# A change to a kernel

A Trainium2 kernel in raw Bass. Each change is traced through the code before it is run; then its result is given, and at the end why.

## The inputs

From the reference program:

~~~python
D_MODEL = 1024
BATCH = 1
SEQ = 1024
DEPTH = 2
DEC_BATCH = 8
DEC_SEQ = 16
PAST_LEN = 128
CHUNK = 64
N_MIXERS = 2
N_A = (DEPTH + 1) // 2
N_B = DEPTH // 2
H_A = 4
DK = D_MODEL // (2 * H_A)
DV = D_MODEL // H_A
QK_W = H_A * DK
V_W = H_A * DV
A_PROJ = 2 * QK_W + 2 * V_W + 2 * H_A
GATE_CAP = 15.0
F_BIAS = 3.0
MLP_CHUNK = 128
G_B = 4
MLP_INNER = 2 * D_MODEL
DG = MLP_INNER // G_B
D_FF = -(-8 * D_MODEL // (3 * 256)) * 256
EPS = 1e-6
kernel_name = 'hybrid_mlstm_chunkmlp_stream_step'
_drawn_inputs = setup_inputs
def setup_inputs(seed: int = 0) -> dict:
    key = jax.random.key(seed)
    ks = jax.random.split(key, 24)
    f32 = jnp.float32
    nrm = lambda k, s, sc: jax.random.normal(k, s, f32) * sc
    a_b_gate = jnp.concatenate([
        nrm(ks[8], (N_A, H_A), 0.1),
        F_BIAS + nrm(ks[9], (N_A, H_A), 0.5)], axis=-1)
    return {
        'x_prompt': nrm(ks[0], (BATCH, SEQ, D_MODEL), 1.0),
        'x_sample': nrm(ks[1], (DEC_BATCH, DEC_SEQ, D_MODEL), 1.0),
        'state_C': nrm(ks[2], (DEC_BATCH, N_A, H_A, DV, DK), 0.1),
        'state_n': nrm(ks[3], (DEC_BATCH, N_A, H_A, DK), 0.5),
        'state_m': nrm(ks[4], (DEC_BATCH, N_A, H_A), 0.5),
        'g_mix': 1.0 + nrm(ks[5], (DEPTH, D_MODEL), 0.02),
        'g_ffn': 1.0 + nrm(ks[6], (DEPTH, D_MODEL), 0.02),
        'g_final': 1.0 + nrm(ks[7], (D_MODEL,), 0.02),
        'a_w_in': nrm(ks[10], (N_A, D_MODEL, A_PROJ), D_MODEL ** -0.5),
        'a_b_gate': a_b_gate,
        'a_g_out': 1.0 + nrm(ks[11], (N_A, V_W), 0.02),
        'a_w_out': nrm(ks[12], (N_A, V_W, D_MODEL), V_W ** -0.5),
        'b_w_in': nrm(ks[13], (N_B, D_MODEL, 2 * MLP_INNER), D_MODEL ** -0.5),
        'b_g_v': 1.0 + nrm(ks[14], (N_B, MLP_INNER), 0.02),
        'b_w_s': nrm(ks[15], (N_B, G_B, MLP_CHUNK, MLP_CHUNK), MLP_CHUNK ** -0.5),
        'b_b_s': 1.0 + nrm(ks[16], (N_B, G_B, MLP_CHUNK), 0.02),
        'b_w_out': nrm(ks[17], (N_B, MLP_INNER, D_MODEL), MLP_INNER ** -0.5),
        'f_w_gu': nrm(ks[18], (DEPTH, D_MODEL, 2 * D_FF), D_MODEL ** -0.5),
        'f_w_down': nrm(ks[19], (DEPTH, D_FF, D_MODEL), D_FF ** -0.5),
    }
def setup_inputs(seed=0):
    import zlib
    import numpy as np
    out = dict(_drawn_inputs(seed))
    spreads = {}
    factors = {'g_ffn': 2.974, 'g_final': 2.865, 'a_g_out': 4.658, 'b_g_v': 2.786, 'b_b_s': 5.418}
    for name, (base, spread) in spreads.items():
        noise = np.random.default_rng([zlib.crc32(name.encode()), seed]).standard_normal(out[name].shape)
        drawn = base * np.exp(spread * noise) if base else spread * noise
        out[name] = __import__('jax').numpy.asarray(drawn.astype(out[name].dtype))
    for name, factor in factors.items():
        out[name] = (out[name] * factor).astype(out[name].dtype)
    return out
~~~

## The kernel

This version passes the check below. Parts that the changes do not touch are left out, as marked.

~~~python
from contextlib import ExitStack
import concourse.bass as bass
import concourse.mybir as mybir
from concourse.alu_op_type import AluOpType as ALU
ACT = mybir.ActivationFunctionType
F32 = mybir.dt.float32
F32R = mybir.dt.float32r
AX_X = mybir.AxisListType.X
P = 128
D = 1024
KD = D // P
SEQ = 1024
DEC_B, DEC_S = 8, 16
NT = (SEQ + DEC_B * DEC_S) // P
NP = SEQ // P
TOK = NT * P
NG = 3
TG = TOK // NG
TPG = NT // NG
H, DK, DV = 4, 128, 256
QK_W, V_W = H * DK, H * DV
A_PROJ = 2 * QK_W + 2 * V_W + 2 * H
CAP = 15.0
INNER = 2 * D
NF = INNER // P
G_B = 4
FPG = NF // G_B
D_FF = 2816
# ... lines 29 to 35 stand in the diff
        self.base = before.end if before else 0
        self.n, self.slots = len(slots), slots
        self.end = self.base + iterations * self.n
        self.back = back
    def count(self, i, u, add=0):
        return i * self.n + (self.base + u + add)
# ... lines 42 to 45 left out
N_FFN = D_FF // (2 * P)
W_GATES = WeightPhase(None, 1, [0], [5])
W_HEADS = WeightPhase(W_GATES, H, [2, 1, 0, 2, 0, 2, 1, 0], [3, 3, 3, 3, 2, 2, 5, 3])
W_FFN0 = WeightPhase(W_HEADS, N_FFN, [2, 1, 0, 2, 1, 0], [3] * 6)
W_BV = WeightPhase(W_FFN0, NF // 4, [2, 1, 0, 1], [3, 2, 3, 2])
W_BU = WeightPhase(W_BV, NF // 4, [2, 1, 0, 1], [3, 2, 3, 2])
W_BO = WeightPhase(W_BU, KD // 2, [2, 0, 2, 0], [2] * 4)
W_FFN1 = WeightPhase(W_BO, N_FFN, [1, 2, 0, 1, 2, 0], [3] * 6)
# ... lines 54 to 64 left out
def build(nc, x_prompt, x_sample, state_C, state_n, state_m, g_mix, g_ffn, g_final,
# ... lines 66 to 69 left out
    with ctx:
        def sb(name, shape, dt=F32, stack=ctx):
            return stack.enter_context(nc.sbuf_tensor(name, shape, dt))
        def sem(name):
            return ctx.enter_context(nc.semaphore(name))
        xT = sb("xT", [P, KD, TOK])
        w_raw = [sb(f"w_raw{r}", [P, KD, P]) for r in range(2)]
        w_hi = [sb(f"w_hi{s}", [P, KD, P], F32R) for s in range(3)]
        w_lo = [sb(f"w_lo{s}", [P, KD, P], F32R) for s in range(3)]
# ... lines 79 to 84 stand in the diff
        with ExitStack() as part:
            xn_hi = sb("xn_hi", [P, KD, TOK], F32R, part)
            xn_lo = sb("xn_lo", [P, KD, TOK], F32R, part)
        with ExitStack() as part:
            x_in = sb("x_in", [P, NT, D], F32, part)
# ... lines 90 to 95 stand in the diff
        with ExitStack() as part:
            def pa(name, shape, dt=F32):
                return sb(name, shape, dt, part)
            sq_a = pa("sq_a", [P, KD, TG])
            ssum_a = pa("ssum_a", [P, TG])
            rstd_a = pa("rstd_a", [P, TG])
# ... lines 102 to 147 left out
        with ExitStack() as part:
            hg_hi = sb("hg_hi", [P, 2, TOK], F32R, part)
            hg_lo = sb("hg_lo", [P, 2, TOK], F32R, part)
# ... lines 151 to 163 stand in the diff
                w_s_in = sb("w_s_in", [P, G_B, P], F32, sub)
            hold_b = sb("hold_b", [P, G_B * P], F32, part)
# ... lines 166 to 178 stand in the diff
        const_ok = sem("const_ok")
        x_loaded = [sem(f"x_loaded{g}") for g in range(NG)]
# ... lines 181 to 183 left out
        raw_loaded = [sem("raw_loaded0"), sem("raw_loaded1")]
# ... lines 185 to 191 stand in the diff
        gt_mm, gt_act, gt_scaled, gt_tr, gate_pe, gate_dve, gate_act = (
# ... lines 193 to 199 left out
        wd_mm, wd_add = sem("wd_mm"), sem("wd_add")
        c_loaded, n_loaded, c_stored = sem("c_loaded"), sem("n_loaded"), sem("c_stored")
# ... lines 202 to 213 stand in the diff
        ln_stat, ln_root, ln_done = sem("ln_stat"), sem("ln_root"), sem("ln_done")
# ... lines 215 to 217 left out
        bu_mm, bu_gelu, bu_gate, bu_bias = sem("bu_mm"), sem("bu_gelu"), sem("bu_gate"), sem("bu_bias")
        ps_hi, ps_lo, ps_in = sem("ps_hi"), sem("ps_lo"), sem("ps_in")
        bo_mm, bo_add = sem("bo_mm"), sem("bo_add")
        yt_pe, yt_act, yt_dve = sem("yt_pe"), sem("yt_act"), sem("yt_dve")
        block = ctx.enter_context(nc.Block())
        def tok(t, g):
            return t[..., g * TG:(g + 1) * TG]
        def tiles(ap):
            return ap.rearrange("p (c t) -> p c t", c=TPG)
        @block.sync
        def _(sp):
            for g in range(NG):
                for c in range(TPG * g, TPG * g + TPG):
                    src = x_prompt[0, c * P:(c + 1) * P, :] if c < NP else x_sample.rearrange("b s d -> (b s) d")
# ... lines 232 to 239 left out
            def load(phase, i, u, src, width=P):
# ... lines 241 to 243 left out
                dst = w_raw[r][:, :, 0:width]
                if len(src.shape) == 2:
                    dst = w_raw[r][:, :, :].rearrange("p k n -> p (k n)")
# ... lines 247 to 261 left out
            with sp.Fori(0, H) as h:
# ... lines 263 to 277 left out
                sp.dma_start(n_prompt[0, 0].rearrange("h (d o) -> h d o", o=1)[bass.ds(h, 1)]
                             .rearrange("a d o -> (a d) o"), c_out[:, 2, 0:1]).then_inc(c_stored, 16)
                sp.wait_ge(t_dve, h * N_DVE + taken(ticket("un")))
                for j in range(2):
                    sp.dma_start(c_to[bass.ds(h, 1), j].rearrange("o v b d -> (o v) b d"), c_nat[:, j, :, :])\
                        .then_inc(c_stored, 16)
                sp.dma_start(n_to[bass.ds(h, 1)].rearrange("o b d -> (o b) d"), n_nat[:, :]).then_inc(c_stored, 16)
            def ffn(layer, phase):
                gu = f_w_gu[layer].rearrange("(k p) n -> p k n", p=P)
                down = f_w_down[layer].rearrange("(k p) n -> k p n", p=P)
                with sp.Fori(0, N_FFN) as i:
                    for c in range(2):
                        load(phase, i, 2 * c, gu[:, :, bass.ds(i * (2 * P) + c * P, P)])
                        load(phase, i, 2 * c + 1, gu[:, :, bass.ds(i * (2 * P) + (D_FF + c * P), P)])
                    for c in range(2):
                        load(phase, i, 4 + c, down[bass.ds(i * 2 + c, 1)].rearrange("o p n -> (o p) n"))
            ffn(0, W_FFN0)
            b_in = b_w_in[0].rearrange("(k p) n -> p k n", p=P)
# ... lines 296 to 302 stand in the diff
                             b_w_s[0, :, 0:DEC_S, 0:DEC_S].rearrange("g t s -> t g s")).then_inc(b_loaded, 16)
            sp.wait_ge(bw_copied, 2)
            def load_gain(q):
                if q >= 2:
                    sp.wait_ge(row_stored[q % 2], 16)
                sp.dma_start(row_buf[q % 2], b_g_v[0:1, q * RQ:(q + 1) * RQ].to_broadcast([P, RQ]))\
                    .then_inc(gv_loaded[q % 2], 16)
            def store_rows(q):
                sp.wait_ge(gv_done, q + 1)
# ... lines 312 to 330 left out
            for c in range(NT):
                sp.wait_ge(yt_act, c + 1)
                sp.wait_ge(yt_dve, c + 1)
                dst = y_prompt[0, c * P:(c + 1) * P, :] if c < NP else y_sample.rearrange("b s d -> (b s) d")
# ... lines 335 to 338 left out
        def _(pool):
            n = 0
            def link(ins):
                nonlocal n
                n += 1
                ins.then_inc(pool_step, 1)
                pool.wait_ge(pool_step, n)
            nc.gpsimd.memset(w_raw[0][:, :, :], 0.0).then_inc(raw_clear, 1)
            link(nc.gpsimd.memset(ident[:, :], 0.0))
            link(nc.gpsimd.affine_select(out=ident[:, :], in_=ident[:, :], compare_op=ALU.not_equal, fill=1.0,
                                         base=0, pattern=[[-1, P]], channel_multiplier=1))
# ... lines 350 to 413 left out
        def _(pe):
            for _ in range(FREE_UNITS - 1):
                pe.drain().then_inc(used, 1)
# ... lines 417 to 426 left out
            def xn(g):
                return (lambda k: tok(xn_hi[:, k, :], g)), (lambda k: tok(xn_lo[:, k, :], g))
# ... lines 429 to 439 stand in the diff
            for c in range(NT):
                if c % TPG == 0:
                    pe.wait_ge(x_loaded[c // TPG], 16 * TPG)
                for half in range(2):
                    t = 2 * c + half
                    if t >= 8:
                        pe.wait_ge(xt_act if half else xt_dve, (t - 8) // 2 + 1)
# ... lines 447 to 451 left out
            pe.wait_ge(xt_dve, 6)
# ... lines 453 to 459 stand in the diff
                ins = unit_piece(W_GATES, 0, g, g)
# ... lines 461 to 489 left out
            with pe.Fori(0, H) as h:
                hi, lo = xn(0)
                for u in range(6):
                    pe.wait_ge(split, W_HEADS.count(h, u, 1))
                    for g in range(NG):
# ... lines 495 to 503 left out
                        if 0 <= n < 9:
                            turn = n
                            if n < 3:
                                pe.wait_ge(a_evac, h * 6 + 3 + n + 1)
                                src = tok(kT[:, :], n)
# ... lines 509 to 603 left out
                pe.wait_ge(split, W_HEADS.count(h, 7, 1))
                for g in range(NG):
                    pe.wait_ge(a_hlo, h * 6 + 2 * g + 2)
                    for j in range(KD):
# ... lines 608 to 610 left out
                        else:
                            pe.wait_ge(wd_add, h * 24 + n - 6 + 1)
                        for a in range(2):
                            ins = passes(bank(n % 6), W_HEADS.slots[6 + a], [j], lambda k: tok(h_hi[:, a, :], g),
# ... lines 615 to 629 stand in the diff
                                pe.wait_ge(gs, i * 6 + g + 1)
                            ins = unit_piece(phase, 2 * c, g, g)
                            ins.then_inc(gm, 1)
                        pe.wait_ge(split, phase.count(i, 2 * c + 1, 1))
                        for g in range(NG):
                            if c == 0:
                                pe.wait_ge(da, i * 24 + 3 + g + 1)
                            else:
# ... lines 638 to 643 stand in the diff
                        for j in range(KD):
                            m = KD * g + j
                            if m < 3:
                                pe.wait_ge(gs, i * 6 + 3 + m + 1)
                            elif m < 6:
                                pe.wait_ge(hf, i * 6 + m + 1)
                            else:
                                pe.wait_ge(da, i * 24 + m + 1)
                            for a in range(2):
                                ins = passes(bank(m % 6), phase.slots[4 + a], [j], lambda k: tok(hg_hi[:, a, :], g),
# ... lines 654 to 686 stand in the diff
            for a, src in enumerate((w_s_in, w_s_smp)):
                for g in range(G_B):
                    ins = pe.transpose(ps[a][:, g * P:(g + 1) * P], src[:, g, :], ident[:, :])
                ins.then_inc(bw_tr, 1)
            pe.wait_ge(mix_ok, 1)
            pe.wait_ge(bv_tok, 12 * (NF // 4))
            for c in range(NT):
                pe.wait_ge(ln_done, c + 1)
                for q in range(4):
# ... lines 696 to 698 left out
                    for k in range(FPG):
                        f = FPG * q + k
                        ins = pe.matmul(ps[t % 8][:, k * P:(k + 1) * P], vs[:, c, f, :], mix[:, c // NP, q, :],
                                        start=True, stop=True)
# ... lines 703 to 708 stand in the diff
                    for g in range(NG):
# ... lines 710 to 712 left out
                        ins.then_inc(bu_mm, 1)
            pe.wait_ge(ps_in, NG * FPG)
            with pe.Fori(0, KD // 2) as i:
                for u in range(4):
                    j, a = u // 2, u % 2
                    pe.wait_ge(split, W_BO.count(i, u, 1))
                    for g in range(NG):
                        if a == 0:
                            pe.wait_ge(bo_add, i * 6 + 3 * j + g + 1)
                        ins = passes(bank(3 * j + g), W_BO.slots[u], range(KD),
                                     lambda k: p_hi[:, TPG * g:TPG * (g + 1), KD * a + k, :],
# ... lines 724 to 757 stand in the diff
                               ps[(2 * c + 1) % 8][:, :].rearrange("p (k t) -> p k t", k=4), ACT.Copy)\
                    .then_inc(xt_act, 1)
# ... lines 760 to 766 stand in the diff
                    act.wait_ge(small_loaded, 32)
                    act.activation(g_bias[:, :], g_bias[:, :], ACT.Copy, scale=1.0 / CAP).then_inc(act_step, 1)
                    act.wait_ge(act_step, 1)
                act.activation(tok(gT[0:2 * H, :], g), bank(g)[0:2 * H, :], ACT.Tanh, bias=g_bias[:, :],
                               scale=1.0 / CAP).then_inc(gt_act, 1)
            act.wait_ge(gt_scaled, 2)
            act.activation(small[:, 1, :, :], small[:, 1, :, :], ACT.Exp, scale=-1.0).then_inc(act_step, 1)
            act.wait_ge(act_step, 2)
            act.activation(small[:, 1, :, :], small[:, 1, :, :], ACT.Ln, bias=ones[:, 0:1]).then_inc(gate_act, 1)
# ... lines 776 to 778 left out
            with act.Fori(0, H) as h:
                for g in range(NG):
                    act.wait_ge(a_mm, h * 18 + g + 1)
                    act.activation(tok(qT[:, :], g), bank(g), ACT.Copy, scale=float(DK) ** -0.5).then_inc(a_evac, 1)
# ... lines 783 to 805 left out
                act.activation(c_smp[:, :, DV], ps[t % 8][:, 0:DEC_B], ACT.Copy).then_inc(t_act, 1)
                t = ticket("cfin")
                act.wait_ge(t_dve, h * N_DVE + taken(ticket("u", NP - 1)))
                act.wait_ge(c_stored, h * 80)
                act.activation(c_out[:, 2, 0:1], state[:, NP, DV:DV + 1], ACT.Copy).then_inc(act_step, 1)
# ... lines 811 to 818 left out
                act.wait_ge(a_fac, h)
# ... lines 820 to 844 stand in the diff
            for c in range(NT):
                for q in range(4):
                    t = 4 * c + q
                    if t % 2:
# ... lines 849 to 851 left out
                        act.activation(vs[:, c, FPG * q:FPG * (q + 1), :],
                                       ps[t % 8][:, :].rearrange("p (f t) -> p f t", f=FPG), ACT.Copy)\
# ... lines 854 to 860 stand in the diff
                g, q = n // FPG, n % FPG
                for f in range(4 * q, 4 * q + 4):
                    ins = act.activation(tiles(tok(p_lo[:, f, :], g)), vs[:, g * TPG:(g + 1) * TPG, f, :], ACT.Copy)
                ins.then_inc(ps_hi, 1)
            p_round(0)
            for n in range(NG * FPG):
# ... lines 867 to 870 left out
                for c in range(TPG * g, TPG * (g + 1)):
# ... lines 872 to 883 stand in the diff
            def link(ins):
                nonlocal n_link
# ... lines 886 to 915 stand in the diff
                                ps[(2 * c) % 8][:, :].rearrange("p (k t) -> p k t", k=4)).then_inc(xt_dve, 1)
# ... lines 917 to 923 stand in the diff
            dve.tensor_scalar(gT[0:2 * H, :], gT[0:2 * H, :], CAP, None, ALU.mult).then_inc(gt_scaled, 1)
            dve.wait_ge(gt_tr, 1)
            link(dve.tensor_copy(gtok[:, :, :].rearrange("p c g -> p (c g)"), ps[3][:, 0:NT * 2 * H]))
# ... lines 927 to 932 left out
            dve.tensor_tensor(lf, lf, tmp, ALU.subtract).then_inc(gate_dve, 1)
            dve.wait_ge(gate_pe, 1)
            link(dve.tensor_copy(bt, ps[4][:, 0:H * NT].rearrange("p (h c) -> p h c", h=H)))
            dve.tensor_tensor(a, ig, bt, ALU.subtract).then_inc(gate_dve, 1)
# ... lines 937 to 978 left out
            with dve.Fori(0, H) as h:
# ... lines 980 to 1070 left out
                ssq, r, t2, std = (nstat[:, k, :] for k in range(4))
# ... lines 1072 to 1084 left out
                for g in range(NG):
                    for j in range(2):
                        t = ticket("ht", 2 * g + j)
                        buf = h_f[:, j * TG:(j + 1) * TG]
                        dve.wait_ge(t_pe, h * NTICK + t + 1)
                        dve.scalar_tensor_tensor(buf, bank(t), g_h[:, j:j + 1], tok(sig_o[:, j, :], g),
                                                 ALU.mult, ALU.mult).then_inc(t_dve, 1)
                        dve.wait_ge(t_dve, h * N_DVE + taken(t))
                        hlink(dve.tensor_copy(tok(h_hi[:, j, :], g), buf))
                        dve.tensor_tensor(tok(h_lo[:, j, :], g), buf, tok(h_hi[:, j, :], g).bitcast(F32),
                                          ALU.subtract).then_inc(a_hlo, 1)
                for n in range(24):
                    g, j = n // KD, n % KD
                    dve.wait_ge(wd_mm, h * 24 + n + 1)
                    dve.tensor_tensor(tok(xT[:, j, :], g), tok(xT[:, j, :], g), bank(n % 6), ALU.add).then_inc(wd_add, 1)
                while step < HS:
# ... lines 1101 to 1117 stand in the diff
                            dve.wait_ge(h_his[layer], i * 6 + m + 1)
                            dve.tensor_tensor(tok(hg_lo[:, c, :], g), buf, tok(hg_hi[:, c, :], g).bitcast(F32),
                                              ALU.subtract).then_inc(h_los[layer], 1)
                    for m in range(24):
                        g, j = m // KD, m % KD
# ... lines 1123 to 1134 stand in the diff
            vrow = vs[:, :, :, :].rearrange("p c f t -> p c (f t)")
            for c in range(NT):
# ... lines 1137 to 1163 left out
            dve.drain().then_inc(bw_copied, 1)
            dve.drain().then_inc(mix_ok, 1)
            for c in range(NT):
# ... lines 1167 to 1172 left out
                for q4 in range(0, 4, 2):
                    t = 4 * c + q4
                    dve.wait_ge(mx_mm, 4 * c + 4)
                    dve.tensor_copy(vs[:, c, FPG * q4:FPG * (q4 + 1), :],
                                    ps[t % 8][:, :].rearrange("p (f t) -> p f t", f=FPG)).then_inc(mx_dve, 1)
            dve.wait_ge(b_mixed, 16)
            dve.wait_ge(mx_act, 2 * NT)
# ... lines 1180 to 1185 stand in the diff
                    piece = vs[:, g * TPG:(g + 1) * TPG, bass.ds(i * 4 + u, 1), :].rearrange("p c o t -> p c (o t)")
                    buf = t_b[:, n % 2, :]
                    gain = gains[:, bass.ds(i * 4 + (G_V + u), 1)]
# ... lines 1189 to 1193 left out
                    else:
                        dve.scalar_tensor_tensor(tiles(buf)[:, 0:2, :], piece[:, 0:2, :], gain,
                                                 pr.to_broadcast([P, 2, P]), ALU.mult, ALU.add)
                        ins = dve.scalar_tensor_tensor(
# ... lines 1198 to 1203 stand in the diff
            for g in range(NG):
                for q4 in range(FPG):
# ... lines 1206 to 1211 left out
            for _ in range(6):
                dve.drain().then_inc(bo_add, 1)
            with dve.Fori(0, KD // 2) as i:
                for n in range(6):
                    j, g = n // 3, n % 3
# ... lines 1217 to 1227 stand in the diff
_OUTS = [(1, SEQ, D), (DEC_B, DEC_S, D), (1, 1, H, DV, DK), (1, 1, H, DK), (1, 1, H),
         (DEC_B, 1, H, DV, DK), (DEC_B, 1, H, DK), (DEC_B, 1, H), (DEC_B, 1, DEC_S, INNER)]
# ... lines 1230 to 1244 left out
~~~

## The check

Each version is built for the chip and then run in the instruction-level simulator with its race detector on. The run must end, and the outputs must be finite and agree with the reference within bounds. A version can fail by a data race, a semaphore race, a deadlock, NaN or inf, wrong values, a read of memory that it has not written, or a refusal by the build. The simulator fills memory that was never written with NaN and refuses most reads of bytes that still belong to an earlier tile. The race detector takes semaphore waits and drains, with what follows from them, as order. Queue order serves between TensorE's matmuls and transposes, except in the row-tile case below; on another engine it does not order a compute instruction's write after an earlier compute instruction's read, whatever the distance. It also counts as data races, when nothing orders them, two engines on one PSUM bank and 32-partition quadrant, reads included; two matmuls from different row tiles of one tiling mode into one bank and quadrant; and two Pool instructions in which different Q7 cores both read or both write the same 16 partitions, the cores being counted from each operand's start partition. A wait on an engine's compute instruction covers its earlier compute instructions. Most reads of SBUF or PSUM bytes last written under another tensor's name are refused, padding included.

## Change 1, to the kernel above

~~~diff
--- before.py
+++ after.py
@@ -29,7 +29,7 @@
 EPS = 1e-6
 BIG = 1e30
 FREE_UNITS = 5
-G_MIX, G_FFN, G_FINAL, G_OUT, G_V, G_ALL = 0, 2 * KD, 4 * KD, 5 * KD, 6 * KD, 6 * KD + NF
+G_OUT, G_MIX, G_FFN, G_FINAL, G_V, G_ALL = 0, KD, 3 * KD, 5 * KD, 6 * KD, 6 * KD + NF
 Q_A, Q_M, Q_WI, Q_EMT, Q_WS, Q_DECAY, NQ = 0, 1, 2, 3, 4, 5, 6
 class WeightPhase:
     def __init__(self, before, iterations, slots, back):
@@ -79,6 +79,7 @@
         ident = sb("ident", [P, P])
         ones = sb("ones", [P, P])
         gains = sb("gains", [P, G_ALL])
+        r_tok = gains[:, 0:NT]
         tri = sb("tri", [P, P])
         tri_s = sb("tri_s", [P, P])
         eps_t = sb("eps_t", [P, 1])
@@ -90,6 +91,7 @@
             gain_rows = sb("gain_rows", [G_ALL, P], F32, part)
         with ExitStack() as part:
             y_out = sb("y_out", [P, NT, D], F32, part)
+            x_gain = sb("x_gain", [P, KD, TOK], F32, part)
         with ExitStack() as part:
             p_lo = sb("p_lo", [P, NF, TOK], F32R, part)
         hold = sb("hold_xn", [P, 2 * KD * TOK])
@@ -151,13 +153,12 @@
             silu = sb("silu", [P, 2, NG, TG], F32, part)
             h_tmp = sb("h_tmp", [P, 2, TG], F32, part)
             sq_f = sb("sq_f", [P, KD, TG], F32, part)
-            ssum_f = sb("ssum_f", [P, TG], F32, part)
-            rstd_f = sb("rstd_f", [P, TG], F32, part)
+            ssum_f = sb("ssum_f", [P, 2, TOK], F32, part)
+            rstd_f = sb("rstd_f", [P, TOK], F32, part)
         with ExitStack() as part:
             vs = sb("vs", [P, NT, NF, P], F32, part)
         with ExitStack() as part:
             p_hi = sb("p_hi", [P, NT, NF, P], F32R, part)
-            mix = sb("mix", [P, 2, G_B, P], F32, part)
             with ExitStack() as sub:
                 bias_b = sb("bias_b", [P, G_B, P], F32, sub)
             with ExitStack() as sub:
@@ -166,13 +167,16 @@
             with ExitStack() as sub:
                 w_s_smp = sb("w_s_smp", [P, G_B, P], F32, sub)
             t_b = sb("t_b", [P, 2, TG], F32, part)
+            with ExitStack() as sub:
+                mix = sb("mix", [P, 2, G_B, P], F32, sub)
+            with ExitStack() as sub:
+                stat = sb("stat", [P, NT, 4, 6], F32, sub)
+                mv = sb("mv", [P, NT, 2], F32, sub)
+                rs_v = sb("rs_v", [P, NT, 2], F32, sub)
+            with ExitStack() as sub:
+                rstd_b = sb("rstd_b", [P, TOK], F32, sub)
         RQ = INNER // 4
         row_buf = [w_s_in[:, :, :].rearrange("p g s -> p (g s)"), t_b[:, :, :].rearrange("p a t -> p (a t)")[:, 0:RQ]]
-        with ExitStack() as part:
-            vs_pad = sb("vs_pad", [P, NT, NF, P], F32, part)
-            stat = sb("stat", [P, NT, 4, 6], F32, part)
-            mv = sb("mv", [P, NT, 2], F32, part)
-            rs_v = sb("rs_v", [P, NT, 2], F32, part)
         ps = [ctx.enter_context(nc.psum_tensor(f"ps{b}", [P, 512], F32)) for b in range(8)]
         def bank(b, n=TG):
             return ps[b % 8][:, 0:n]
@@ -185,7 +189,9 @@
         raw_clear = sem("raw_clear")
         hi_split, split, used = sem("hi_split"), sem("units_split"), sem("units_used")
         squared, summed, mean_sq, rooted = sem("squared"), sem("summed"), sem("mean_sq"), sem("rooted")
-        n_full, n_hi, n_lo = sem("n_full"), sem("n_hi"), sem("n_lo")
+        r_sum, r_root, r_done = sem("r_sum"), sem("r_root"), sem("r_done")
+        r_diag, r_wide, r_ready = sem("r_diag"), sem("r_wide"), sem("r_ready")
+        xn_full, n_full, n_hi, n_lo = sem("xn_full"), sem("n_full"), sem("n_hi"), sem("n_lo")
         dve_step = sem("dve_step")
         act_step = sem("act_step")
         pool_step = sem("pool_step")
@@ -202,12 +208,15 @@
         stored = sem("stored")
         g_mm = [sem(f"g_mm{x}") for x in range(2)]
         u_mm = [sem(f"u_mm{x}") for x in range(2)]
+        g_scaled = [sem(f"g_scaled{x}") for x in range(2)]
+        s_scaled = [sem(f"s_scaled{x}") for x in range(2)]
         g_silu = [sem(f"g_silu{x}") for x in range(2)]
         h_full = [sem(f"h_full{x}") for x in range(2)]
         h_his = [sem(f"h_his{x}") for x in range(2)]
         h_los = [sem(f"h_los{x}") for x in range(2)]
         d_mm = [sem(f"d_mm{x}") for x in range(2)]
         d_add = [sem(f"d_add{x}") for x in range(2)]
+        bv_scaled, bu_scaled = sem("bv_scaled"), sem("bu_scaled")
         bv_mm, bv_gelu, bv_tr, bv_tok = sem("bv_mm"), sem("bv_gelu"), sem("bv_tr"), sem("bv_tok")
         b_loaded, b_mixed = sem("b_loaded"), sem("b_mixed")
         bw_tr, bw_copied, mix_ok = sem("bw_tr"), sem("bw_copied"), sem("mix_ok")
@@ -296,7 +305,7 @@
             with sp.Fori(0, NF // 4) as i:
                 for u in range(4):
                     load(W_BV, i, u, b_in[:, :, bass.ds(i * (4 * P) + (INNER + u * P), P)])
-            sp.wait_ge(bv_tr, 12 * (NF // 4))
+            sp.wait_ge(bv_tr, 2 + 12 * (NF // 4))
             sp.dma_start(w_s_in[:, :, :], b_w_s[0].rearrange("g t s -> t g s")).then_inc(b_loaded, 16)
             for b in range(DEC_B):
                 sp.dma_start(w_s_smp[b * DEC_S:(b + 1) * DEC_S, :, 0:DEC_S],
@@ -429,11 +438,23 @@
             def unit_piece(phase, u, g, b):
                 hi, lo = xn(g)
                 return passes(bank(b), phase.slots[u], range(KD), hi, lo, True, True, g == 0)
-            def norm(n):
-                for g in range(NG):
-                    pe.wait_ge(summed, 3 * n + g + 1)
-                    pe.matmul(bank(6 + g % 2), ones[:, :], (ssum_a if n == 0 else ssum_f)[:, :],
-                              start=True, stop=True).then_inc(mean_sq, 1)
+            def norm0():
+                for g in range(NG):
+                    pe.wait_ge(summed, g + 1)
+                    pe.matmul(bank(6 + g % 2), ones[:, :], ssum_a[:, :], start=True, stop=True).then_inc(mean_sq, 1)
+            def row_sums(n):
+                for c in range(NT):
+                    pe.wait_ge(summed, NG * n + c // TPG + 1)
+                    for half in range(2):
+                        ins = pe.matmul(bank(6, NT)[:, c:c + 1], ssum_f[:, half, c * P:(c + 1) * P], ones[:, 0:1],
+                                        start=half == 0, stop=half == 1)
+                ins.then_inc(r_sum, 1)
+            def widen(k, src):
+                for g in range(NG):
+                    pe.wait_ge(r_diag, NG * k + g + 1)
+                    if g == 2:
+                        pe.wait_ge(r_ready, NG * k + 1)
+                    pe.matmul(bank(7 - g % 2), ones[:, :], src(g), start=True, stop=True).then_inc(r_wide, 1)
             def xn_ready(n, g):
                 pe.wait_ge(n_lo, KD * (NG * n + g + 1))
             pe.wait_ge(const_ok, 1)
@@ -453,7 +474,7 @@
             pe.transpose(ps[2][:, 0:G_ALL], gain_rows[:, :], ident[0:G_ALL, 0:G_ALL]).then_inc(xt_pe, 1)
             pe.wait_ge(xt_dve, NT + 1)
             pe.wait_ge(xt_act, NT)
-            norm(0)
+            norm0()
             pe.wait_ge(split, 1)
             for g in range(NG):
                 xn_ready(0, g)
@@ -615,15 +636,15 @@
                                          lambda k: tok(h_lo[:, a, :], g), a == 0, a == 1,
                                          n == (0, NG * KD - 1)[a])
                         ins.then_inc(wd_mm, 1)
-            def ffn(layer, phase, n):
-                norm(n)
+            def ffn(layer, phase, n, k):
                 gm, um, gs, hf, hl, dm, da = (x[layer] for x in (g_mm, u_mm, g_silu, h_full, h_los, d_mm, d_add))
-                for g in range(NG):
-                    xn_ready(n, g)
-                with pe.Fori(0, N_FFN) as i:
+                def body(i):
+                    first = type(i) is int
                     for c in range(2):
                         pe.wait_ge(split, phase.count(i, 2 * c, 1))
                         for g in range(NG):
+                            if first and c == 0:
+                                xn_ready(n, g)
                             if c == 0:
                                 pe.wait_ge(da, i * 24 + g + 1)
                             else:
@@ -638,6 +659,10 @@
                                 pe.wait_ge(hf, i * 6 + g + 1)
                             ins = unit_piece(phase, 2 * c + 1, g, 3 + g)
                             ins.then_inc(um, 1)
+                            if first and c == 0 and g == 0:
+                                row_sums(n)
+                            if first and c == 0 and g == 1:
+                                widen(k, lambda g: sq_f[:, g, :])
                     pe.wait_ge(split, phase.count(i, 5, 1))
                     for g in range(NG):
                         pe.wait_ge(hl, i * 6 + 3 + g + 1)
@@ -654,33 +679,50 @@
                                              lambda k: tok(hg_lo[:, a, :], g), a == 0, a == 1,
                                              m == (0, NG * KD - 1)[a])
                             ins.then_inc(dm, 1)
-            ffn(0, W_FFN0, 1)
-            norm(2)
-            for g in range(NG):
-                xn_ready(2, g)
-            with pe.Fori(0, NF // 4) as i:
+                body(0)
+                with pe.Fori(1, N_FFN) as i:
+                    body(i)
+            ffn(0, W_FFN0, 1, 0)
+            def v_turn(i, m):
+                pe.wait_ge(bv_gelu, i * 12 + m + 1)
+                if type(i) is not int or m >= 2:
+                    pe.wait_ge(bv_tok, i * 12 + (m - 1))
+                for c in range(TPG):
+                    ins = pe.transpose(bank(6 + m % 2)[:, c * P:(c + 1) * P],
+                                       t_b[:, m % 2, c * P:(c + 1) * P], ident[:, :])
+                ins.then_inc(bv_tr, 1)
+            for _ in range(2):
+                pe.drain().then_inc(bv_tr, 1)
+            for n in range(12):
+                u, g = n // 3, n % 3
+                if g == 0:
+                    pe.wait_ge(split, W_BV.count(0, u, 1))
+                if u == 0:
+                    xn_ready(2, g)
+                if n == 0:
+                    pe.wait_ge(d_add[0], 6 + 24 * N_FFN)
+                if n >= 6:
+                    pe.wait_ge(bv_gelu, n - 6 + 1)
+                unit_piece(W_BV, u, g, n % 6).then_inc(bv_mm, 1)
+                if n == 3:
+                    row_sums(2)
+                if n == 4:
+                    widen(1, lambda g: sq_f[:, g, :])
+                    pe.wait_ge(r_ready, NG * 2)
+                for m in range(min(2 * (n - 5), n - 1), min(2 * (n - 4), n)):
+                    if n >= 5:
+                        v_turn(0, m)
+            v_turn(0, 11)
+            with pe.Fori(1, NF // 4) as i:
                 for u in range(4):
                     pe.wait_ge(split, W_BV.count(i, u, 1))
-                    for g in range(NG + (u == 3)):
+                    for g in range(NG):
                         n = 3 * u + g
-                        if n < 12:
-                            if n < 6:
-                                pe.wait_ge(bv_gelu, i * 12)
-                            else:
-                                pe.wait_ge(bv_gelu, i * 12 + n - 6 + 1)
-                            ins = unit_piece(W_BV, u, g, n % 6)
-                            ins.then_inc(bv_mm, 1)
+                        pe.wait_ge(bv_gelu, i * 12 + (n - 5))
+                        unit_piece(W_BV, u, g, n % 6).then_inc(bv_mm, 1)
                         if n >= 1:
-                            m = n - 1
-                            pe.wait_ge(bv_gelu, i * 12 + m + 1)
-                            if m >= 2:
-                                pe.wait_ge(bv_tok, i * 12 + m - 2 + 1)
-                            else:
-                                pe.wait_ge(bv_tok, i * 12)
-                            for c in range(TPG):
-                                ins = pe.transpose(bank(6 + m % 2)[:, c * P:(c + 1) * P],
-                                                   t_b[:, m % 2, c * P:(c + 1) * P], ident[:, :])
-                            ins.then_inc(bv_tr, 1)
+                            v_turn(i, n - 1)
+                v_turn(i, 11)
             pe.wait_ge(b_loaded, 16 * (1 + DEC_B))
             pe.wait_ge(bv_gelu, 12 * (NF // 4))
             pe.wait_ge(bw_copied, 1)
@@ -703,6 +745,7 @@
                     ins.then_inc(mx_mm, 1)
             pe.wait_ge(mx_act, 2 * NT)
             pe.wait_ge(mx_dve, 2 * NT)
+            widen(2, lambda g: t_b[:, g % 2, :])
             with pe.Fori(0, NF // 4) as i:
                 for u in range(4):
                     pe.wait_ge(split, W_BU.count(i, u, 1))
@@ -724,34 +767,53 @@
                                      lambda k: tok(p_lo[:, KD * a + k, :], g), a == 0, a == 1, g == 0)
                         if a == 1:
                             ins.then_inc(bo_mm, 1)
-            ffn(1, W_FFN1, 3)
-            norm(4)
-            pe.wait_ge(n_full, NG * KD * 5)
+            ffn(1, W_FFN1, 3, 3)
+            pe.wait_ge(d_add[1], 6 + 24 * N_FFN)
             for c in range(NT):
                 for half in range(2):
                     t = 2 * c + half
+                    if t == 6:
+                        row_sums(4)
+                        pe.wait_ge(r_done, 4)
                     if t >= 8:
                         pe.wait_ge(yt_act if half else yt_dve, (t - 8) // 2 + 1)
+                    pe.wait_ge(n_full, KD * (c // TPG + 1))
                     for k in range(4):
                         ins = pe.transpose(ps[t % 8][:, k * P:(k + 1) * P],
-                                           xT[:, 4 * half + k, c * P:(c + 1) * P], ident[:, :])
+                                           x_gain[:, 4 * half + k, c * P:(c + 1) * P], ident[:, :])
                     ins.then_inc(yt_pe, 1)
         @block.scalar
         def _(act):
-            def norm(n):
-                for g in range(NG):
-                    sq = sq_a if n == 0 else sq_f
-                    std = rstd_a if n == 0 else rstd_f
+            def norm0():
+                for g in range(NG):
                     if g:
-                        act.wait_ge(n_lo if n < 4 else n_full, KD * (NG * n + g))
-                    act.activation(sq[:, :, :], tok(xT[:, :, :], g), ACT.Square).then_inc(squared, 1)
-                    act.wait_ge(mean_sq, NG * n + g + 1)
-                    act.activation(std[:, :], bank(6 + g % 2), ACT.Sqrt, bias=eps_t[:, :], scale=1.0 / D)\
+                        act.wait_ge(n_lo, KD * g)
+                    act.activation(sq_a[:, :, :], tok(xT[:, :, :], g), ACT.Square).then_inc(squared, 1)
+                    act.wait_ge(mean_sq, g + 1)
+                    act.activation(rstd_a[:, :], bank(6 + g % 2), ACT.Sqrt, bias=eps_t[:, :], scale=1.0 / D)\
                         .then_inc(rooted, 1)
-                    if n < 4:
-                        for k in range(KD):
-                            act.wait_ge(n_full, KD * (NG * n + g) + k + 1)
-                            act.activation(tok(xn_hi[:, k, :], g), sq[:, k, :], ACT.Copy).then_inc(n_hi, 1)
+                    for k in range(KD):
+                        act.wait_ge(xn_full, KD * g + k + 1)
+                        act.activation(tok(xn_hi[:, k, :], g), sq_a[:, k, :], ACT.Copy).then_inc(n_hi, 1)
+            def norm(n, gain, added, base, late=None):
+                done = 0
+                for g in range(NG):
+                    for k in range(KD):
+                        act.wait_ge(added, base + KD * g + k + 1)
+                        out, says = (xn_hi, n_hi) if n < 4 else (x_gain, n_full)
+                        act.activation(tok(out[:, k, :], g), tok(xT[:, k, :], g), ACT.Copy,
+                                       scale=gains[:, gain + k:gain + k + 1]).then_inc(says, 1)
+                    if late is None or g == NG - 1:
+                        if late is not None:
+                            late()
+                        while done <= g:
+                            if done:
+                                act.wait_ge(summed, NG * n + done)
+                            act.activation(sq_f[:, :, :], tok(xT[:, :, :], done), ACT.Square).then_inc(squared, 1)
+                            done += 1
+                act.wait_ge(r_sum, n if n < 4 else 4)
+                act.activation(r_tok[:, :], bank(6, NT), ACT.Sqrt, bias=eps_t[:, :], scale=1.0 / D)\
+                    .then_inc(r_root, 1)
             for c in range(NT):
                 act.wait_ge(xt_pe, 2 * c + 2)
                 act.activation(xT[:, 4:8, c * P:(c + 1) * P],
@@ -760,7 +822,7 @@
             act.wait_ge(const_ok, 1)
             act.wait_ge(xt_dve, NT + 1)
             act.wait_ge(xt_act, NT)
-            norm(0)
+            norm0()
             for g in range(NG):
                 act.wait_ge(gt_mm, g + 1)
                 if g == 0:
@@ -820,25 +882,19 @@
                 act.wait_ge(a_sqrt, h * 2 + 1)
                 act.activation(nstat[:, 3, :], nstat[:, 2, :], ACT.Sqrt, bias=eps_t[:, :], scale=1.0 / DV)\
                     .then_inc(a_sqrt, 1)
-            def ffn(layer, n):
-                norm(n)
+            def ffn(layer):
                 with act.Fori(0, N_FFN) as i:
                     for c in range(2):
                         for g in range(NG):
-                            act.wait_ge(g_mm[layer], i * 6 + 3 * c + g + 1)
+                            act.wait_ge(g_scaled[layer], i * 6 + 3 * c + g + 1)
                             act.activation(silu[:, c, g, :], bank(g), ACT.Silu).then_inc(g_silu[layer], 1)
-            act.wait_ge(wd_add, 24 * H)
-            act.wait_ge(c_stored, 80 * H)
-            ffn(0, 1)
-            act.wait_ge(d_add[0], 6 + 24 * N_FFN)
-            norm(2)
+            norm(1, G_FFN, wd_add, 24 * (H - 1), lambda: act.wait_ge(c_stored, 80 * H))
+            ffn(0)
+            norm(2, G_MIX + KD, d_add[0], 6 + 24 * (N_FFN - 1))
             with act.Fori(0, NF // 4) as i:
                 for n in range(12):
-                    act.wait_ge(bv_mm, i * 12 + n + 1)
-                    if n >= 2:
-                        act.wait_ge(bv_tr, i * 12 + n - 2 + 1)
-                    else:
-                        act.wait_ge(bv_tr, i * 12)
+                    act.wait_ge(bv_scaled, i * 12 + n + 1)
+                    act.wait_ge(bv_tr, i * 12 + n + 1)
                     act.activation(t_b[:, n % 2, :], bank(n % 6), ACT.Gelu_apprx_tanh).then_inc(bv_gelu, 1)
             act.wait_ge(ln_stat, 1)
             act.activation(rs_v[:, :, 0], mv[:, :, 1], ACT.Sqrt, bias=eps_t[:, :]).then_inc(ln_root, 1)
@@ -854,7 +910,7 @@
                             .then_inc(mx_act, 1)
             with act.Fori(0, NF // 4) as i:
                 for n in range(12):
-                    act.wait_ge(bu_mm, i * 12 + n + 1)
+                    act.wait_ge(bu_scaled, i * 12 + n + 1)
                     act.activation(bank(n % 6), bank(n % 6), ACT.Gelu_apprx_tanh).then_inc(bu_gelu, 1)
             act.wait_ge(bu_gate, 6 + 12 * (NF // 4))
             def p_round(n):
@@ -872,12 +928,13 @@
                     ins = act.activation(p_hi[:, c, 4 * q:4 * q + 4, :], vs[:, c, 4 * q:4 * q + 4, :], ACT.Copy)
                 ins.then_inc(ps_in, 1)
             act.wait_ge(bo_add, 6 + NG * KD)
-            ffn(1, 3)
-            act.wait_ge(d_add[1], 6 + 24 * N_FFN)
-            norm(4)
+            norm(3, G_FFN + KD, bo_add, 6)
+            ffn(1)
+            norm(4, G_FINAL, d_add[1], 6 + 24 * (N_FFN - 1))
+            act.wait_ge(r_done, 4)
             for c in range(NT):
                 act.wait_ge(yt_pe, 2 * c + 2)
-                act.activation(y_out[:, c, D // 2:D], ps[(2 * c + 1) % 8][:, :], ACT.Copy).then_inc(yt_act, 1)
+                act.activation(y_out[:, c, D // 2:D], ps[(2 * c + 1) % 8][:, :], ACT.Copy, scale=r_tok[:, c:c + 1]).then_inc(yt_act, 1)
         @block.vector
         def _(dve):
             n_link = 0
@@ -886,30 +943,58 @@
                 n_link += 1
                 ins.then_inc(dve_step, 1)
                 dve.wait_ge(dve_step, n_link)
-            def norm(n, gain):
-                sq = sq_a if n == 0 else sq_f
-                ss = ssum_a if n == 0 else ssum_f
-                std = rstd_a if n == 0 else rstd_f
-                for g in range(NG):
-                    dve.wait_ge(squared, NG * n + g + 1)
-                    link(dve.tensor_tensor(sq[:, 0:4, :], sq[:, 0:4, :], sq[:, 4:8, :], ALU.add))
-                    link(dve.tensor_tensor(sq[:, 0:2, :], sq[:, 0:2, :], sq[:, 2:4, :], ALU.add))
-                    dve.tensor_tensor(ss[:, :], sq[:, 0, :], sq[:, 1, :], ALU.add).then_inc(summed, 1)
-                    dve.wait_ge(rooted, NG * n + g + 1)
-                    link(dve.reciprocal(std[:, :], std[:, :]))
-                    for k in range(KD):
-                        out = sq[:, k, :] if n < 4 else tok(xT[:, k, :], g)
-                        dve.scalar_tensor_tensor(out, tok(xT[:, k, :], g), gains[:, gain + k:gain + k + 1], std[:, :],
-                                                 ALU.mult, ALU.mult).then_inc(n_full, 1)
-                        if n < 4 and k >= 1:
-                            lo(n, g, k - 1)
-                    if n < 4:
-                        lo(n, g, KD - 1)
-            def lo(n, g, k):
-                sq = sq_a if n == 0 else sq_f
-                dve.wait_ge(n_hi, KD * (NG * n + g) + k + 1)
-                dve.tensor_tensor(tok(xn_lo[:, k, :], g), sq[:, k, :], tok(xn_hi[:, k, :], g).bitcast(F32),
-                                  ALU.subtract).then_inc(n_lo, 1)
+            def norm0():
+                for g in range(NG):
+                    dve.wait_ge(squared, g + 1)
+                    link(dve.tensor_tensor(sq_a[:, 0:4, :], sq_a[:, 0:4, :], sq_a[:, 4:8, :], ALU.add))
+                    link(dve.tensor_tensor(sq_a[:, 0:2, :], sq_a[:, 0:2, :], sq_a[:, 2:4, :], ALU.add))
+                    dve.tensor_tensor(ssum_a[:, :], sq_a[:, 0, :], sq_a[:, 1, :], ALU.add).then_inc(summed, 1)
+                    dve.wait_ge(rooted, g + 1)
+                    link(dve.reciprocal(rstd_a[:, :], rstd_a[:, :]))
+                    for k in range(KD + 1):
+                        if k < KD:
+                            dve.scalar_tensor_tensor(sq_a[:, k, :], tok(xT[:, k, :], g),
+                                                     gains[:, G_MIX + k:G_MIX + k + 1], rstd_a[:, :],
+                                                     ALU.mult, ALU.mult).then_inc(xn_full, 1)
+                        if k >= 1:
+                            dve.wait_ge(n_hi, KD * g + k)
+                            dve.tensor_tensor(tok(xn_lo[:, k - 1, :], g), sq_a[:, k - 1, :],
+                                              tok(xn_hi[:, k - 1, :], g).bitcast(F32), ALU.subtract).then_inc(n_lo, 1)
+            def add_up(n, g):
+                dve.wait_ge(squared, NG * n + g + 1)
+                link(dve.tensor_tensor(sq_f[:, 0:4, :], sq_f[:, 0:4, :], sq_f[:, 4:8, :], ALU.add))
+                dve.tensor_tensor(tok(ssum_f[:, :, :], g), sq_f[:, 0:2, :], sq_f[:, 2:4, :], ALU.add)\
+                    .then_inc(summed, 1)
+            def invert(k):
+                dve.wait_ge(r_root, k)
+                dve.reciprocal(r_tok[:, :], r_tok[:, :]).then_inc(r_done, 1)
+                dve.wait_ge(r_done, k)
+            def widen(k, dst, buf, buffers):
+                for g in range(NG):
+                    if g >= buffers:
+                        dve.wait_ge(r_wide, NG * k + g - buffers + 1)
+                    dve.tensor_tensor(tiles(buf(g)), ident[:, :].unsqueeze(1).to_broadcast([P, TPG, P]),
+                                      r_tok[:, g * TPG:(g + 1) * TPG].unsqueeze(2).to_broadcast([P, TPG, P]),
+                                      ALU.mult).then_inc(r_diag, 1)
+                for g in range(NG):
+                    dve.wait_ge(r_wide, NG * k + g + 1)
+                    dve.tensor_copy(tok(dst[:, :], g), bank(7 - g % 2)).then_inc(r_ready, 1)
+                dve.wait_ge(r_ready, NG * k + NG)
+            def norm(n, gain, k, dst):
+                for g in range(NG):
+                    for j in range(KD):
+                        dve.wait_ge(n_hi, KD * (NG * n + g) + j + 1)
+                        dve.scalar_tensor_tensor(tok(xn_lo[:, j, :], g), tok(xT[:, j, :], g),
+                                                 gains[:, gain + j:gain + j + 1],
+                                                 tok(xn_hi[:, j, :], g).bitcast(F32), ALU.mult, ALU.subtract)\
+                            .then_inc(n_lo, 1)
+                    if n != 1:
+                        add_up(n, g)
+                if n == 1:
+                    for g in range(NG):
+                        add_up(n, g)
+                invert(n)
+                widen(k, dst, lambda g: sq_f[:, g, :], 3)
             for c in range(NT):
                 dve.wait_ge(xt_pe, 2 * c + 1)
                 dve.tensor_copy(xT[:, 0:4, c * P:(c + 1) * P],
@@ -917,7 +1002,7 @@
             dve.wait_ge(xt_pe, 2 * NT + 1)
             dve.tensor_copy(gains[:, :], ps[2][:, 0:G_ALL]).then_inc(xt_dve, 1)
             dve.wait_ge(xt_dve, NT + 1)
-            norm(0, G_MIX)
+            norm0()
             lf, tmp, a, cm = (small[:, k, :, :] for k in range(4))
             bt, mp, mt, mn = (small[:, k, :, :] for k in range(4, 8))
             dve.wait_ge(gt_act, NG)
@@ -1101,17 +1186,25 @@
                     hlink(dve.memset(nstat[:, 2, 0:1], 0.0))
                 assert step == HS, step
             n_link = base + HS * H
-            def ffn(layer, n):
-                norm(n, G_FFN + KD * layer)
+            def ffn(layer, n, k):
                 for _ in range(6):
                     dve.drain().then_inc(d_add[layer], 1)
+                norm(n, G_FFN + KD * layer, k, rstd_f)
                 with dve.Fori(0, N_FFN) as i:
                     for c in range(2):
                         for g in range(NG):
                             m = 3 * c + g
+                            dve.wait_ge(g_mm[layer], i * 6 + m + 1)
+                            dve.tensor_tensor(bank(g), bank(g), tok(rstd_f[:, :], g), ALU.mult)\
+                                .then_inc(g_scaled[layer], 1)
+                        for g in range(NG):
+                            m = 3 * c + g
                             buf = h_tmp[:, m % 2, :]
+                            dve.wait_ge(g_silu[layer], i * 6 + m + 1)
+                            dve.tensor_tensor(silu[:, c, g, :], silu[:, c, g, :], tok(rstd_f[:, :], g), ALU.mult)\
+                                .then_inc(s_scaled[layer], 1)
+                            dve.wait_ge(s_scaled[layer], i * 6 + m + 1)
                             dve.wait_ge(u_mm[layer], i * 6 + m + 1)
-                            dve.wait_ge(g_silu[layer], i * 6 + m + 1)
                             dve.tensor_tensor(buf, silu[:, c, g, :], bank(3 + g), ALU.mult).then_inc(h_full[layer], 1)
                             dve.wait_ge(h_full[layer], i * 6 + m + 1)
                             dve.tensor_copy(tok(hg_hi[:, c, :], g), buf).then_inc(h_his[layer], 1)
@@ -1123,12 +1216,14 @@
                         dve.wait_ge(d_mm[layer], i * 24 + m + 1)
                         dve.tensor_tensor(tok(xT[:, j, :], g), tok(xT[:, j, :], g), bank(m % 6), ALU.add)\
                             .then_inc(d_add[layer], 1)
-            ffn(0, 1)
-            norm(2, G_MIX + KD)
+            ffn(0, 1, 0)
+            norm(2, G_MIX + KD, 1, rstd_b)
             with dve.Fori(0, NF // 4) as i:
                 for n in range(12):
                     u, g = n // 3, n % 3
-                    dve.wait_ge(bv_tr, i * 12 + n + 1)
+                    dve.wait_ge(bv_mm, i * 12 + n + 1)
+                    dve.tensor_tensor(bank(n % 6), bank(n % 6), tok(rstd_b[:, :], g), ALU.mult).then_inc(bv_scaled, 1)
+                    dve.wait_ge(bv_tr, i * 12 + n + 3)
                     dve.tensor_copy(vs[:, g * TPG:(g + 1) * TPG, bass.ds(i * 4 + u, 1), :].rearrange("p c o t -> p c (o t)"),
                                     tiles(bank(6 + n % 2))).then_inc(bv_tok, 1)
             dve.wait_ge(bv_tok, 12 * (NF // 4))
@@ -1180,6 +1275,7 @@
             dve.wait_ge(row_stored[1], 32)
             for _ in range(6):
                 dve.drain().then_inc(bu_gate, 1)
+            widen(2, rstd_b, lambda g: t_b[:, g % 2, :], 2)
             with dve.Fori(0, NF // 4) as i:
                 for n in range(12):
                     u, g = n // 3, n % 3
@@ -1198,6 +1294,8 @@
                             tiles(buf)[:, 2, :].rearrange("p (b s) -> p b s", b=DEC_B),
                             piece[:, 2, :].rearrange("p (b s) -> p b s", b=DEC_B), gain, sm, ALU.mult, ALU.add)
                     ins.then_inc(bu_bias, 1)
+                    dve.wait_ge(bu_mm, i * 12 + n + 1)
+                    dve.tensor_tensor(bank(n % 6), bank(n % 6), tok(rstd_b[:, :], g), ALU.mult).then_inc(bu_scaled, 1)
                     dve.wait_ge(bu_bias, i * 12 + n + 1)
                     dve.wait_ge(bu_gelu, i * 12 + n + 1)
                     dve.tensor_tensor(piece, tiles(buf), tiles(bank(n % 6)), ALU.mult).then_inc(bu_gate, 1)
@@ -1217,11 +1315,13 @@
                     dve.wait_ge(bo_mm, i * 6 + n + 1)
                     out = tok(xT[:, :, :], g)[:, bass.ds(i * 2 + j, 1), :].rearrange("p o t -> p (o t)")
                     dve.tensor_tensor(out, out, bank(n), ALU.add).then_inc(bo_add, 1)
-            ffn(1, 3)
-            norm(4, G_FINAL)
+            ffn(1, 3, 3)
+            for g in range(NG):
+                add_up(4, g)
+            invert(4)
             for c in range(NT):
                 dve.wait_ge(yt_pe, 2 * c + 1)
-                dve.tensor_copy(y_out[:, c, 0:D // 2], ps[(2 * c) % 8][:, :]).then_inc(yt_dve, 1)
+                dve.tensor_scalar(y_out[:, c, 0:D // 2], ps[(2 * c) % 8][:, :], r_tok[:, c:c + 1], None, ALU.mult).then_inc(yt_dve, 1)
 _INS = ['x_prompt', 'x_sample', 'state_C', 'state_n', 'state_m', 'g_mix', 'g_ffn', 'g_final',
         'a_w_in', 'a_b_gate', 'a_g_out', 'a_w_out', 'b_w_in', 'b_g_v', 'b_w_s', 'b_b_s', 'b_w_out',
         'f_w_gu', 'f_w_down']
~~~

### Trace

1. The hunks, in order.
 - Gain columns are renumbered, G_OUT first.
 - `r_tok = gains[:, 0:NT]` and `x_gain` are new; `ssum_f` and `rstd_f` grow.
 - `mix`, `stat`, `mv`, `rs_v` move behind `t_b`, beside new `rstd_b`.
 - 13 semaphores are added. SP's `bv_tr` wait becomes 2+48.
 - PE gains `row_sums` (bank 6), `widen` (banks 7, 6, 7), a peeled first FFN trip and a rewritten BV loop.
 - ACT and DVE norms 1 to 4 store x·gain and postpone 1/rms. DVE scales PSUM banks in the FFN, BV and BU.
 - The ending scales y by `r_tok`.

2. Does `r_tok` destroy live gains? NT = 9, so columns 0..8: all of G_OUT and column 0 of G_MIX layer 0. The latter is read only in `norm0`, G_OUT in the heads. The first write waits on `r_sum`, which follows `summed`, then `squared`, an ACT increment after the heads, with DVE past them too. Layer 1's mix gains start at column 16, FFN at 24, final at 40, G_V at 48. No live column is lost.

3. Layout. `hold_xn` is 2·8·1152·4 = 73,728 bytes; `y_out` and `x_gain` are 36,864 each and fit exactly. `x_gain` covers old `xn_lo`. ACT writes it after `d_add[1]` of the last trip, hence after that trip's `d_mm`; in-order PE has finished its gate and up reads. `p_hi` is 73,728; small buffers 2,048; `t_b` 3,072; then the shared slot, where `rstd_b` needs 4,608. The part grows about 512 bytes over the old 4,096 + 2,048 + 3,072.

4. Do `mix` and `stat` now collide? Formerly `mix` sat right after `p_hi` and `stat` right after the equal-sized `vs_pad`, at one address, so the overlap is not new. `rstd_b` is the newcomer. Its BV reads precede `stat` by `dve.wait_ge(bv_tok, 12 * (NF // 4))`, whose last increment follows the last scale. Its second fill follows `mix`'s reads because DVE copies after `r_wide`, which PE issues after the mixing matmuls. It is rewritten whole before reuse, so names match.

5. Can ACT overwrite `xn_hi` too early? Norm 1 waits `wd_add` ≥ 72+8g+k+1. The wd loop is group-major (`g, j = n // KD, n % KD`), so the count names the right piece, and `wd_mm` follows all xn reads of head 3. Norms 2 and 4 use group-major `d_add` with 6 drains: base 6+24·10. Norm 3 is suspect: `bo_add` runs feature-major, and `p_lo` lies under xn. The retained `act.wait_ge(bo_add, 6 + NG * KD)` stands before `norm(3, ...)` and settles both order and aliasing.

6. Head buffers under `sq_f`: for n = 1 squares are held until `late()` with `c_stored` 80·H and all 96 `wd_add`. Squares then run 0, 1, 2, with `summed` ≥ 4 and ≥ 5 between. DVE defers `add_up` likewise for n = 1, so neither side waits in a ring.

7. Row sums: each column c has its own pair, start then accumulate; the next start clears bits, not finished data. `r_sum` reaches 1, 2, 3, 4, matching ACT's waits; `r_root` and `r_done` match `invert(n)`. ACT reads bank 6 before `widen` reuses it, via `r_root`, `r_done`, `r_diag`.

8. `widen`, k = 2, two buffers: diagonals 0 and 1 give `r_diag` 7 and 8; the third waits `r_wide` 7 before reusing `t_b[:, 0]`. PE's g = 2 waits `r_diag` 9 and `r_ready` 7 (bank 7 copied). DVE issues the third diagonal before copying, and `r_wide` 7 needs nothing later, so no cycle. For k = 0, 1, 3 three `sq_f` rows are separate. Final `r_ready` 3k+3 makes the row readable by DVE. The product ones·diag gives r across partitions.

9. FFN first trip: PE's gate pieces need `d_add` 1..6, supplied by drains moved ahead of DVE's norm. PE then does up g = 0, `row_sums`, up g = 1, `widen`. ACT and DVE norms need only these, not `g_mm`. In the loop DVE scales bank g, ACT waits `g_scaled`, PE's rewrite waits `g_silu`. `silu` is scaled, `s_scaled` awaited, then multiplied with the up bank: silu(r·G)·r·U, the right value. Each product has at most one PSUM input.

10. BV first trip: two PE drains give `bv_tr` = 2. At n = 4 PE waits `r_ready` 6, so banks 6 and 7 are free. Turns emitted: n=5: 0,1; 6: 2,3; 7: 4,5; 8: 6,7; 9: 8; 10: 9; 11: 10; then 11. DVE scales n only after copying turn n-1. Turn 1 needs gelu 2, needs scale 2, needs `bv_tok` 1, needs turn 0: already issued. Turn 7 needs matmul 7, issued before n = 8's turns. n = 6 waits gelu 1, after turns 0 and 1. No ring.

11. BV counts: ACT gelu n waits `bv_tr` 12i+n+1, meaning turn n-2 done, so its `t_b` half is free. DVE's copy waits n+3. At i = 1, n = 0 the bank wait is 7, gelu 6 of trip 0, which last used bank 0. At the end `bv_tr` = 50, SP's value, so the `t_b` alias `w_s_smp` is loaded after the last transpose. Unprinted lines cannot be checked for other `bv_tr` users.

12. BU: bias, scale after `bu_mm`, ACT on `bu_scaled`, gate after `bu_gelu`; of DVE and ACT, PE needs only `bu_gate`. The new step adds no backward wait. `r_tok` still holds norm 2's value at `widen(2)`.

13. Ending: transposes t = 0..5 need `n_full` 8. At t = 6 bank 6 first takes `row_sums(4)`, then PE waits `r_done` 4 before overwriting it. ACT waits `r_done` before scaling; DVE's `invert(4)` waits it. The [P,1] fp32 scales are SBUF operands, which the Trainium skill allows for ScalarE and VectorE. ACT's rounded x·gain and DVE's multiply-subtract yield hi and lo of one product.

14. Nothing printed fails. The riskiest new access is norm 3's ACT write to `xn_hi` over `p_lo`, closed by the retained `bo_add` 30 wait; next is `rstd_b` in the shared slot, closed by `bv_tok` and `r_wide`. The forecast is a pass, with doubt left for unprinted lines.

Verdict before the run: it passes the check (chance of passing: 77 in 100).

### Result

The version passed the check.

## Why change 1 passed

A near version deadlocked:

~~~text
DeadlockException: Deadlock detected!
simulate(): machine quiescent with 5 timeline(s) still parked — deadlock:
  Core 0: PE waits for ACT, ACT waits for DVE, DVE waits for PE.
  The program has branches, so an instruction said to be still to come may never run.
  Core 0: PE is stuck at I-3591 (EventSemaphore, just before kernel.py:691): bv_gelu (Sem188) is 10 and must be >= 12. ACT I-6522 (Activation, kernel.py:899) adds 1 on each pass of its loop, and ACT is stuck in that loop at I-6571; 11 more instructions would add to it.
[cut]
~~~

From that version to this one:

~~~diff
--- before.py
+++ after.py
@@ -710,8 +710,7 @@
                     widen(1, lambda g: sq_f[:, g, :])
                     pe.wait_ge(r_ready, NG * 2)
-                if n >= 5:
-                    for m in range(*((2 * (n - 5), 2 * (n - 5) + 2) if n < 11 else (0, 0))):
-                        if m < n:
-                            v_turn(0, m)
+                for m in range(min(2 * (n - 5), n - 1), min(2 * (n - 4), n)):
+                    if n >= 5:
+                        v_turn(0, m)
             v_turn(0, 11)
             with pe.Fori(1, NF // 4) as i:
~~~

The easiest place to break was the peeled first BV trip. There PE delays its transposes until `n >= 5` and must still issue all twelve.

The line that keeps this right is `for m in range(min(2 * (n - 5), n - 1), min(2 * (n - 4), n)):`. It gives turns 0,1; 2,3; 4,5; 6,7; then 8, 9 and 10 at n = 9, 10 and 11. `v_turn(0, 11)` follows.

The near version took pairs and dropped any `m` not below `n`. At n = 9 it issued 8 and dropped 9, at n = 10 it dropped 10 and 11, and at n = 11 the range was empty. Turns 9 and 10 were never issued, so `bv_tr` stopped at 2 + 9 = 11.

DVE's copy 9 needs `bv_tr` 12, and scale 10 comes after that copy, so `bv_scaled` stays at 10 and ACT makes only 10 gelus. PE in `v_turn(0, 11)` needs 12. The message says exactly "bv_gelu (Sem188) is 10 and must be >= 12" and gives the ring PE, ACT, DVE. The ACT and DVE wait values are cut from it, so those two are likely, derived from the code.

The deciding rule comes from the code: every counted increment that an engine makes must be issued before a wait of its own that depends on it.

The trace in hindsight. The forecast was right. Step 10 decided it: its list "9: 8; 10: 9; 11: 10; then 11" recounts correctly and covers all twelve turns, exactly where the near version lost two. Step 11's totals also hold: 2 + 48 = 50 for `bv_tr`, and 7 for the bank wait at i = 1.

One sentence of step 9 is inexact: the first gate pieces wait for `d_add` 1 to 3 and the up pieces for 4 to 6, not the gate pieces for all six. The six drains supply both, so its conclusion stands.

Step 4 leaned on left-out lines: that `stat` and `mix` do not collide in use was rested on the overlap being old, while the writes of `mix` and the statistics are not printed. Step 11 left open other users of `bv_tr`. The pass settles both for the checker; nothing was run on a chip.

To carry over. When a loop trip is peeled and its follow-up work delayed and batched, list the indices issued at every trip, the last ones above all, and check that each occurs once before the first wait that counts on it.
